# A change to a kernel

A Trainium2 kernel in raw Bass. Each change is traced through the code before it is run; then its result is given, and at the end why.

## The inputs

From the reference program:

~~~python
D_MODEL = 1024
BATCH = 1
SEQ = 256
DEPTH = 2
N_MIXERS = 4
MIXER_WIDTH = D_MODEL // N_MIXERS
D_MIX = N_MIXERS * MIXER_WIDTH
GROUPS_PER_MIXER = 4
GROUP_DIM = MIXER_WIDTH // GROUPS_PER_MIXER
D_IN_PROJ = 8 * MIXER_WIDTH
SCONV_K = 3
SGU_CHUNK = 128
CCONV_K = 31
POOL_WINDOWS = (2, 4, 8, 16)
N_XATTN_HEADS = 4
XATTN_HEAD_DIM = D_MODEL // N_XATTN_HEADS
N_MEM = 256
D_FF = 2816
EPS = 1e-6
kernel_name = "hybrid_parallel_group_macaron_decoder"
_drawn_inputs = setup_inputs
def setup_inputs(seed: int = 0) -> dict:
    key = jax.random.key(seed)
    ks = iter(jax.random.split(key, 32))
    L, D, W = DEPTH, D_MODEL, MIXER_WIDTH
    def nrm(shape, fan_in):
        return jax.random.normal(next(ks), shape, jnp.float32) * (fan_in ** -0.5)
    def gain(shape):
        return 1.0 + 0.02 * jax.random.normal(next(ks), shape, jnp.float32)
    def small(shape):
        return 0.02 * jax.random.normal(next(ks), shape, jnp.float32)
    return {
        "x": jax.random.normal(next(ks), (BATCH, SEQ, D), jnp.float32),
        "mem": jax.random.normal(next(ks), (BATCH, N_MEM, D), jnp.float32),
        "norm_ffn1": gain((L, D)),
        "ffn1_w_in": nrm((L, D, 2 * D_FF), D),
        "ffn1_w_out": nrm((L, D_FF, D), D_FF),
        "norm_mix": gain((L, D)),
        "mix_w_in": nrm((L, D, D_IN_PROJ), D),
        "sconv_w": nrm((L, SCONV_K, W), SCONV_K),
        "sgu_norm_g": gain((L, W)),
        "sgu_w": nrm((L, GROUPS_PER_MIXER, SGU_CHUNK, SGU_CHUNK), SGU_CHUNK),
        "sgu_b": gain((L, GROUPS_PER_MIXER, SGU_CHUNK)),
        "cconv_w": nrm((L, CCONV_K, W), CCONV_K),
        "cconv_ln_g": gain((L, W)),
        "cconv_ln_b": small((L, W)),
        "pool_w": nrm((L, len(POOL_WINDOWS), GROUP_DIM, GROUP_DIM), GROUP_DIM),
        "pool_scale": gain((L, W)),
        "mix_w_out": nrm((L, D_MIX, D), D_MIX),
        "norm_xattn": gain((L, D)),
        "norm_mem": gain((L, D)),
        "xattn_wq": nrm((L, D, D), D),
        "xattn_wkv": nrm((L, D, 2 * D), D),
        "xattn_wo": nrm((L, D, D), D),
        "norm_ffn2": gain((L, D)),
        "ffn2_w_in": nrm((L, D, 2 * D_FF), D),
        "ffn2_w_out": nrm((L, D_FF, D), D_FF),
        "norm_final": gain((D,)),
    }
def setup_inputs(seed=0):
    import zlib
    import numpy as np
    out = dict(_drawn_inputs(seed))
    spreads = {}
    factors = {'norm_ffn1': 4.308,
     'sgu_norm_g': 8.0,
     'sgu_b': 5.839,
     'cconv_ln_g': 8.0,
     'cconv_ln_b': 8.0,
     'pool_scale': 6.34,
     'norm_xattn': 8.0,
     'norm_mem': 8.0,
     'norm_ffn2': 6.785,
     'norm_final': 2.798}
    for name, (base, spread) in spreads.items():
        noise = np.random.default_rng([zlib.crc32(name.encode()), seed]).standard_normal(out[name].shape)
        drawn = base * np.exp(spread * noise) if base else spread * noise
        out[name] = __import__('jax').numpy.asarray(drawn.astype(out[name].dtype))
    for name, factor in factors.items():
        out[name] = (out[name] * factor).astype(out[name].dtype)
    return out
~~~

## The kernel

This version passes the check below. Parts that the changes do not touch are left out, as marked.

~~~python
from contextlib import ExitStack
import concourse.bass as bass
from concourse import mybir
F32 = mybir.dt.float32
F32R = mybir.dt.float32r
ACT = mybir.ActivationFunctionType
ALU = mybir.AluOpType
AX = mybir.AxisListType
P = 128
EPS = 1e-6
SLOTS = 3
GK = 4
GN = 512
B = 32
def trunk_kernel(nc, x, mem, norm_ffn1, ffn1_w_in, ffn1_w_out, norm_mix, mix_w_in, sconv_w, sgu_norm_g,
                 sgu_w, sgu_b, cconv_w, cconv_ln_g, cconv_ln_b, pool_w, pool_scale, mix_w_out, norm_xattn,
                 norm_mem, xattn_wq, xattn_wkv, xattn_wo, norm_ffn2, ffn2_w_in, ffn2_w_out, norm_final, out):
    _, S, D = x.shape
    L, _, FF2 = ffn1_w_in.shape
    FF = FF2 // 2
    T = S // P
    KT = D // P
    FT = FF // P
    W = sconv_w.shape[2]
    HC = W
    FC = FF // HC
    TAPS_A, TAPS_C = sconv_w.shape[1], cconv_w.shape[1]
    HEADS = 4
    HD = D // HEADS
    SCALE = float(HD) ** -0.5
# ... lines 31 to 38 stand in the diff
    U_Q = U_MO + 4
    U_V1 = U_Q + 4
    U_V = (U_V0, U_V1)
# ... lines 42 to 56 stand in the diff
        return [EXTRA[c] for c in range(FC) if (l, f) == (0, 0) and c in EXTRA]
    def layer_turns(l):
        return ([f"start1{t}" for t in range(T)] + chunk_turns(l, 0) + [f"mi1{t}" for t in range(T)]
# ... lines 60 to 64 left out
    T_NO = {key: i + 1 for i, key in enumerate(T_SEQ)}
    def turn_no(l, name):
        return T_NO[l, name]
# ... lines 68 to 73 stand in the diff
    R_SCONV, R_CCONV, R_SGU, R_LNG, R_LNB, R_PS = 0, TAPS_A, TAPS_A + TAPS_C, TAPS_A + TAPS_C + 1, TAPS_A + TAPS_C + 2, TAPS_A + TAPS_C + 3
    N_PAR = 5 * KT + 2 * ROWS_C
    with ExitStack() as ctx:
        def sb(name, shape, dt=F32):
            return ctx.enter_context(nc.sbuf_tensor(name, shape, dt))
        def sem(name):
            return ctx.enter_context(nc.semaphore(name))
        w_raw = sb("w_raw", [P, SLOTS, GK * GN])
        w_hi = sb("w_hi", [P, SLOTS, GK * GN], F32R)
        w_lo = sb("w_lo", [P, SLOTS, GK * GN], F32R)
        xs = sb("xs", [P, T, D])
        xT = sb("xT", [P, KT, 2, S], F32R)
        hT = sb("hT", [P, FT, 2, S], F32R)
        xT_hi, xT_lo = xT[:, :, 0, :], xT[:, :, 1, :]
        hT_hi, hT_lo = hT[:, :, 0, :], hT[:, :, 1, :]
        MEM_KT, Y_KT = 0, KT
# ... lines 90 to 92 left out
        hfeat = kT[:, 4:8, :].rearrange("p (i k) s -> p i (k s)", i=2)
        xblk, xfeat = kT[:, 0:4, :].rearrange("p k s -> p (k s)"), kT[:, 4:8, :].rearrange("p k s -> p (k s)")
        xg = sb("xg", [P, T, GN])
        gate = sb("gate", [P, T, HC])
        hact = sb("hact", [P, T, HC])
# ... lines 98 to 103 stand in the diff
        sgub = sb("sgub", [P, L, 2, P])
        inv_count = sb("inv_count", [P, 2, S])
        ident = sb("ident", [P, P])
# ... lines 107 to 128 left out
        at = 0
        gluT, at = cut(at, 2, PAD_C + S)
        cacc, at = cut(at, 2, S)
        amT, at = cut(at, 2, PAD_A + S)
        aconv, at = cut(at, 2, S)
        zbd, at = cut(at, T, GN)
        wT, at = cut(at, 2, PAD_D + S)
        sumA, at = cut(at, 2, PAD_D + S)
        sumB, at = cut(at, 2, PAD_D + S)
        zuv, at = cut(at, T, GN)
        sg, at = cut(at, 2, S)
        y32 = aconv
        assert at <= ARENA, at
        at = 0
        probs, at = cut(at, HEADS * T, S)
# ... lines 144 to 150 left out
        v_parts = xT.rearrange("p k i s -> p (k i s)").rearrange("p (n i t c) -> p n i t c", n=2, i=2, t=T)
        at = 0
        mem_sb, at = cut(at, T, D)
        rows_g, at = cut(at, D)
        rows_c, at = cut(at, W)
        sgu_raw, at = cut(at, L * 4, P)
# ... lines 157 to 162 stand in the diff
        wp_landed = [[sem(f"w{u}_landed{j}") for j in range(GK)] for u in range(2)]
        piece_hi, piece_lo = [sem(f"piece_hi{u}") for u in range(2)], [sem(f"piece_lo{u}") for u in range(2)]
        sgub_landed = sem("sgub_landed")
        w_landed = [sem(f"w_landed{i}") for i in range(SLOTS)]
        w_split_hi, w_split = sem("w_split_hi"), sem("w_split")
        unit_done = sem("unit_done")
        consts_ready, pads_ready = sem("consts_ready"), sem("pads_ready")
        par_ready, sguT_ready, memT_ready = sem("par_ready"), sem("sguT_ready"), sem("memT_ready")
        turned = sem("turned")
        x_updated, x_squared = sem("x_updated"), sem("x_squared")
        var_ready, rstd_ready = sem("var_ready"), sem("rstd_ready")
        xg_ready, xT_hi_ready, xT_ready = sem("xg_ready"), sem("xT_hi_ready"), sem("xT_ready")
        gate_ready, hact_ready = sem("gate_ready"), sem("hact_ready")
# ... lines 176 to 178 left out
        hT_hi_ready, hT_ready = sem("hT_hi_ready"), sem("hT_ready")
        mT_gained, mT_hi_ready, mT_ready = sem("mT_gained"), sem("mT_hi_ready"), sem("mT_ready")
        glu_ready, gluT_ready, conv_ready = sem("glu_ready"), sem("gluT_ready"), sem("conv_ready")
        conv_begun, aconv_begun = sem("conv_begun"), sem("aconv_begun")
        cgate_ready, ac_ready = sem("cgate_ready"), sem("ac_ready")
        cnorm_ready = sem("cnorm_ready")
        am_ready, amT_ready, zbd_ready, wT_ready = sem("am_ready"), sem("amT_ready"), sem("zbd_ready"), sem("wT_ready")
        zuv_ready, vhat_ready, sgu_done, pooled_ready, pool_done = [
            sem(n) for n in ("zuv_ready", "vhat_ready", "sgu_done", "pooled_ready", "pool_done")]
        y32_ready, y_hi_ready, y_ready = sem("y32_ready"), sem("y_hi_ready"), sem("y_ready")
        mem_scaled = sem("mem_scaled")
        kT_ready, v0_ready, qscale_ready = [sem(n) for n in ("kT_ready", "v0_ready", "qscale_ready")]
        k_hi_ready, k_ready, q_hi_ready, q_ready = [sem(n) for n in ("k_hi_ready", "k_ready", "q_hi_ready", "q_ready")]
        v_hi_ready, v_ready, p_hi_ready = [sem(n) for n in ("v_hi_ready", "v_ready", "p_hi_ready")]
        scores_done, nmax_ready, probs_ready, pT_ready = [sem(n) for n in ("scores_done", "nmax_ready", "probs_ready", "pT_ready")]
        pv_done, pnorm_ready, oT_hi_ready, oT_ready = [
# ... lines 195 to 200 stand in the diff
            return (2 * l + f) * FC + c
        XRUN = 4 * T * B
# ... lines 203 to 210 left out
        class Layer:
            def __init__(self, l):
                self.l = l
            def at(self, per_layer, const):
                return self.l * per_layer + const
        class Steps:
            def __init__(self, eng, s):
                self.eng, self.s, self.n = eng, s, 0
            def mark(self, ins):
                ins.then_inc(self.s, 1)
                self.n += 1
                return self.n
            def wait(self, n):
                self.eng.wait_ge(self.s, n)
            def link(self, ins):
                self.wait(self.mark(ins))
# ... lines 227 to 231 left out
        block = ctx.enter_context(nc.Block())
        @block.sync
        def _(sp):
# ... lines 235 to 247 left out
            def unit(u, at, parts):
                if (at.l, u) in ((0, 0), (0, 1)):
                    return
                sp.wait_ge(w_split, at.at(UNITS, u + 1))
                sp.sem_inc(passed, 1)
                for dst, src in parts:
                    sp.dma_start(dst, src).then_inc(w_landed[u % SLOTS], 16)
            def pair_parts(u, src, l, a, c0, c1):
                dst = w_raw[:, u % SLOTS, :].rearrange("p (k n) -> p k n", k=GK)
                return [(dst[:, :, i * HC:(i + 1) * HC],
                         src[l, :, a:a + GK, c:c + HC])
                        for i, c in enumerate((c0, c1))]
            def wide_parts(u, src, l, a, nk, c):
                h = nk // 2
# ... lines 262 to 267 stand in the diff
                for at_r, src in ((R_SCONV, sconv_w.rearrange("l j c -> (l j) c")), (R_CCONV, cconv_w.rearrange("l j c -> (l j) c")),
                                  (R_SGU, sgu_norm_g), (R_LNG, cconv_ln_g), (R_LNB, cconv_ln_b), (R_PS, pool_scale)):
                    sp.dma_start(rows_c[L * at_r:L * at_r + src.shape[0], :], src).then_inc(rowsc_landed, 16)
            def mem_rows():
                sp.dma_start(mem_sb, mem.rearrange("o (t p) d -> p (o t) d", p=P)).then_inc(mem_landed, 16)
            def spatial():
                sp.dma_start(sgu_raw, sgu_w.rearrange("l h t s -> t (l h) s")).then_inc(sgu_landed, 16)
# ... lines 275 to 277 left out
                sp.wait_ge(pads_ready, 2)
                for f in range(2):
                    sp.dma_start(poolw_all[64 * f:64 * f + 64, :, :, 64 * f:64 * f + 64].rearrange("p l c d -> p (l c) d"),
                                 pool_w.rearrange("l (c f) p d -> f p (l c) d", f=2)[f]).then_inc(poolw_landed, 16)
            def ffn(l, base, src_in, src_out):
                at = Layer(l)
                for c in range(FC):
                    for j in range(2):
                        u = base + 2 * c + j
# ... lines 287 to 296 stand in the diff
                for i, (c0, c1) in enumerate(MI_COLS):
                    for j in range(2):
                        u = U_MI + 2 * i + j
                        unit(u, at, pair_parts(u, v_mi, l, GK * j, c0, c1))
                for base, src, col, halves in ((U_K, v_kv, 0, 2), (U_V0, v_kv, D, 1), (U_MO, v_mo, 0, 2), (U_Q, v_q, 0, 2),
                                               (U_V1, v_kv, D + GN, 1), (U_WO, v_wo, 0, 2)):
# ... lines 303 to 307 left out
            sp.wait_ge(mT_ready, L * 4)
# ... lines 309 to 364 left out
        @block.scalar
        def _(act):
            for j in range(GK):
                act.dma_start(w_raw[:, 0, j * GN:(j + 1) * GN].rearrange("p (c n) -> p c n", c=2),
                              v_f1i[0, :, j, :].rearrange("p (c n) -> p c n", c=2)[:, :, 0:HC]).then_inc(wp_landed[0][j], 16)
# ... lines 370 to 378 stand in the diff
                    piece_hi[u] if j < GK - 1 else w_split_hi, 1)
            def weights_to(u, at):
                while state["next"] <= u and at.l * UNITS + state["next"] < L * UNITS:
                    split_hi(state["next"], at)
                    state["next"] += 1
            def square(src, n, t, before):
# ... lines 385 to 400 left out
            def squares(b, n, at):
                for t in range(T):
                    act.wait_ge(x_updated, at.at(16, T + 4 * b + 2 * n + t + 1))
                    square(xs, n, t, at.at(16, 8 + 4 * b + 2 * n + t))
            def ffn(l, base, f):
                def chunk(c, at):
                    for t in range(T):
                        act.wait_ge(unit_done, at.at(2 * UNITS, 2 * SLOTS + 2 * (base + 2 * c + 1) + t + 1))
# ... lines 409 to 414 stand in the diff
                        act.wait_ge(var_ready, 1)
                        for i in (2 * (c - 3), 2 * (c - 3) + 1):
# ... lines 417 to 433 stand in the diff
                    xT_hi_part(0, 1, 0, at)
                    xT_hi_part(0, 1, 1, at)
                    weights_to(2, at)
                    for i, (n, t) in enumerate(part):
                        act.wait_ge(x_landed[n][t], 16)
                        square(xs, n, t, i)
                    weights_to(3, at)
                    act.wait_ge(rstd_ready, 1)
                else:
                    state["next"] = 2
                    xT_hi_part(0, 1, 0, at)
                    weights_to(2, at)
                    xT_hi_part(0, 1, 1, at)
# ... lines 447 to 455 stand in the diff
                squares(0, 1, at)
                xT_hi_part(1, 1, 0, at)
                weights_to(U_MI + 2, at)
                xT_hi_part(1, 1, 1, at)
                def mT_hi_part(i):
                    if i >= 2:
                        act.wait_ge(mT_ready, at.at(4, i - 1))
                    for k in range(2):
                        g = G_MEM * KT + 2 * i + k
                        act.activation(xg[:, i % 2, k * S:(k + 1) * S], memT[:, 2 * i + k, :], ACT.Copy,
                                       scale=par_all[:, l, g:g + 1]).then_inc(mT_gained, 1)
# ... lines 467 to 487 left out
                for t in range(T):
                    evac(U_MI + 1, t)
                    act.activation(gate[:, t, :], acc[1][t][:, HC:GN], ACT.Sigmoid,
                                   scale=rstd[:, V_MIX, t:t + 1]).then_inc(cgate_ready, 1)
# ... lines 492 to 499 left out
                for t in range(T):
                    evac(U_MI + 3, t)
                    act.activation(gate[:, t, :], acc[2][t][:, 0:HC], ACT.Copy,
                                   scale=rstd[:, V_MIX, t:t + 1]).then_inc(ac_ready, 1)
# ... lines 504 to 508 left out
                for t in range(T):
                    evac(U_MI + 5, t)
                    act.activation(zbd[:, t, :], acc[0][t][:, :], ACT.Copy,
                                   scale=rstd[:, V_MIX, t:t + 1]).then_inc(zbd_ready, 1)
# ... lines 513 to 515 left out
                for t in range(T):
                    evac(U_MI + 7, t)
                    act.activation(zuv[:, t, :], acc[1][t][:, :], ACT.Copy,
                                   scale=rstd[:, V_MIX, t:t + 1]).then_inc(zuv_ready, 1)
# ... lines 520 to 550 left out
                for ct in range(2):
                    o = 5 * KT + ct * ROWS_C
                    ins = act.activation(y32[:, ct, :], tb[TB["norm"]][:, ct * S:(ct + 1) * S], ACT.Silu,
                                         scale=par_all[:, l, o + R_LNG:o + R_LNG + 1], bias=par_all[:, l, o + R_LNB:o + R_LNB + 1])
# ... lines 555 to 612 left out
                def attn_hi(h):
                    act.wait_ge(pv_done, at.at(HEADS, h + 1))
                    act.copy(hT_hi[:, Y_KT + 2 * h:Y_KT + 2 * h + 2, :],
                             acc[OPAIR[h // 2]][h % 2][:, :].rearrange("p (k s) -> p k s", k=2)).then_inc(oT_hi_ready, 1)
# ... lines 617 to 624 left out
                attn_hi(3)
                boundary(U_WO + 1, 2)
# ... lines 627 to 635 stand in the diff
                weights_to(UNITS + 1, at)
                squares(3, 1, at)
        @block.vector
        def _(dve):
            dve.sem_inc(w_split, SLOTS)
            dve.sem_inc(hact_ready, T)
            dve.sem_inc(hT_ready, 1)
            dve.sem_inc(x_updated, T)
            steps = Steps(dve, dve_step)
# ... lines 645 to 653 stand in the diff
                else:
                    dve.wait_ge(w_split_hi, u + 1)
                cols = slice(j * GN, (j + 1) * GN)
                dve.tensor_tensor(w_lo[:, u, cols], w_raw[:, u, cols], w_hi[:, u, cols].bitcast(F32), ALU.subtract).then_inc(
                    piece_lo[u] if j < GK - 1 else w_split, 1)
            def weights_to(u, at):
                while state["next"] <= u and at.l * UNITS + state["next"] < L * UNITS:
                    split_lo(state["next"], at)
                    state["next"] += 1
# ... lines 663 to 677 left out
            def gained(b, n, t, g, name, at, layer):
                dve.wait_ge(turned, turn_no(at.l, name))
                cols = slice(g * KT + 4 * n, g * KT + 4 * n + 4)
# ... lines 681 to 684 left out
            def xT_lo_part(b, n, t, at):
                dve.wait_ge(xT_hi_ready, at.at(16, 4 * b + 2 * n + t + 1))
                cols = slice(t * P, (t + 1) * P)
# ... lines 688 to 692 left out
            for ct in range(2):
                for f in range(2):
                    k = 2 << (2 * ct + f)
                    rows = inv_count[64 * f:64 * f + 64, ct, :]
# ... lines 697 to 701 left out
            src = tb[0][:, 0:KT * L].rearrange("p (k l) -> p l k", k=KT)
# ... lines 703 to 706 left out
            at0 = Layer(0)
# ... lines 708 to 714 left out
            def extra(name):
                dve.wait_ge(turned, turn_no(0, name))
                i = int(name[-1]) if name[-1].isdigit() else 0
                if name == "gains":
                    src = tb[1][:, 0:KT * 5 * L].rearrange("p (k w l) -> p l w k", k=KT, l=L)
# ... lines 720 to 722 left out
                elif name == "rows":
                    src = tb[1][:, 0:2 * L * ROWS_C].rearrange("p (c r) -> p c r", c=2)
# ... lines 725 to 733 left out
                else:
                    dve.tensor_copy(sguT[:, i, :, :].rearrange("p h t -> p (h t)"), tb[1][:, :]).then_inc(sguT_ready, 1)
            def update(b, n, t, u, pair, factor, at):
                dve.wait_ge(unit_done, at.at(2 * UNITS, 2 * SLOTS + 2 * u + t + 1))
                cols = xs[:, t, n * GN:(n + 1) * GN]
                dve.scalar_tensor_tensor(out=cols, in0=acc[pair][t][:, :], scalar=factor, in1=cols,
                                         op0=ALU.mult, op1=ALU.add).then_inc(x_updated, 1)
            def ffn(l, base, f):
                def chunk(c, at):
                    if chunk_no(l, f, c):
                        dve.wait_ge(hblk_ready, chunk_no(l, f, c))
                    for t in range(T):
                        dve.wait_ge(gate_ready, at.at(4 * FC, 2 * FC * f + 2 * c + t + 1))
# ... lines 747 to 752 stand in the diff
                    g = chunk_no(l, f, c)
                    dve.wait_ge(hact_ready, at.at(4 * FC, T + 2 * FC * f + 2 * c + 2))
                    if g >= 2:
                        dve.wait_ge(hfeat_landed[g % 2], hfeat_count(g - 2))
                    if halves_past(g):
                        dve.wait_ge(xfeat_landed, 16 * NBLK * NBLK * halves_past(g))
                    dve.transpose(hblk[:, g % 2, :].rearrange("p (q k t s) -> p t k q s", q=NBLK, k=2, t=T),
# ... lines 760 to 765 stand in the diff
                        variance(V_MEM, steps)
                    if (l, f) == (0, 0) and c == 6:
                        dve.wait_ge(rstd_ready, 2)
                        for t in range(T):
                            dve.tensor_scalar(mem_sb[:, t, :], mem_sb[:, t, :], rstd[:, V_MEM, t:t + 1], None, ALU.mult).then_inc(mem_scaled, 1)
                    if f == 0 and c == 9:
                        steps.link(dve.memset(gluT[:, :, 0:PAD_C], 0.0))
                        steps.link(dve.memset(amT[:, :, 0:PAD_A], 0.0))
                        steps.link(dve.memset(wT[:, :, 0:PAD_D], 0.0))
# ... lines 775 to 790 stand in the diff
                    state["next"] = 2
                if l == 0:
# ... lines 793 to 800 left out
                    variance(V_X, steps)
                else:
                    for t in range(T):
                        gained(0, 1, t, G_FFN1, f"start1{t}", at, l)
# ... lines 805 to 823 stand in the diff
                xT_lo_part(1, 1, 1, at)
                dve.wait_ge(x_squared, at.at(16, 8 + 4))
                variance(V_MIX, steps)
                weights_to(U_MI + 2, at)
                def mT_lo_part(i):
                    kt = slice(MEM_KT + 2 * i, MEM_KT + 2 * i + 2)
                    dve.wait_ge(mT_hi_ready, at.at(4, i + 1))
                    dve.tensor_tensor(hT_lo[:, kt, :], xg[:, i % 2, :].rearrange("p (k s) -> p k s", k=2),
                                      hT_hi[:, kt, :].bitcast(F32), ALU.subtract).then_inc(mT_ready, 1)
                def y_lo(i, kt, buf):
                    dve.wait_ge(y_hi_ready, at.at(4, i + 1))
                    rows = slice(Y_KT + kt, Y_KT + kt + 2)
                    dve.tensor_tensor(hT_lo[:, rows, :], buf, hT_hi[:, rows, :].bitcast(F32), ALU.subtract).then_inc(y_ready, 1)
                taps = {"n": 2, "last": [None, None]}
                def conv_taps(count):
                    if taps["n"] == 2:
                        dve.wait_ge(conv_begun, at.at(1, 1))
                    for i in range(taps["n"], min(taps["n"] + count, 2 * TAPS_C)):
                        j, ct = i // 2, i % 2
                        o = 5 * KT + ct * ROWS_C + R_CCONV + j
                        src, tap = gluT[:, ct, j:j + S], par_all[:, l, o:o + 1]
                        if j > 1:
                            steps.wait(taps["last"][ct])
                        ins = dve.scalar_tensor_tensor(out=cacc[:, ct, :], in0=src, scalar=tap, in1=cacc[:, ct, :],
# ... lines 848 to 876 left out
                last = [None, None]
                for j in range(1, TAPS_A):
                    for ct in range(2):
                        o = 5 * KT + ct * ROWS_C + R_SCONV + j
                        src, tap = amT[:, ct, j:j + S], par_all[:, l, o:o + 1]
                        if j > 1:
                            steps.wait(last[ct])
                        ins = dve.scalar_tensor_tensor(out=aconv[:, ct, :], in0=src, scalar=tap, in1=aconv[:, ct, :],
# ... lines 885 to 908 left out
                halves = [(sumA, 0), (sumB, 1)]
                for s_, f in halves:
                    rows = slice(64 * f, 64 * f + 64)
# ... lines 912 to 1011 left out
                def attn_lo(h):
                    rows = slice(Y_KT + 2 * h, Y_KT + 2 * h + 2)
# ... lines 1014 to 1045 left out
                values_lo(1, 1, acc[VPAIR[1]][1][:, :])
                probs_lo(2)
                probs_lo(3)
                weights_to(U_WO + 2, at)
                attn_lo(2)
                attn_lo(3)
# ... lines 1052 to 1072 stand in the diff
            dve.wait_ge(gf_landed, 16)
            gf = memT[:, 0:4, :].rearrange("p k s -> p (k s)")
            for t in range(T):
                dve.scalar_tensor_tensor(out=xs[:, t, :], in0=xs[:, t, :], scalar=rstd[:, V_X, t:t + 1], in1=gf,
                                         op0=ALU.mult, op1=ALU.mult).then_inc(final_ready, 1)
        @block.tensor
        def _(pe):
            pe.sem_inc(unit_done, 2 * SLOTS)
# ... lines 1081 to 1122 left out
            def first_unit(u, b_n, first, between=None):
# ... lines 1124 to 1133 left out
                pair, slot, k0 = u // 2, u % SLOTS, GK * (u % 2)
# ... lines 1135 to 1159 left out
            def unit(u, at, pair, s_hi, s_lo, k0, first, last, before=None, between=None, order=None, after_two=None):
                pe.wait_ge(w_split, at.at(UNITS, SLOTS + u + 1))
                slot = u % SLOTS
                nk = unit_kt(u)
                for t in range(T):
                    if before:
                        before(t)
                    for i, j in enumerate(order or range(nk)):
                        if after_two and (t, i) == (0, 2):
                            after_two()
                        hi = s_hi[:, k0 + j, t * P:(t + 1) * P]
                        lo = s_lo[:, k0 + j, t * P:(t + 1) * P]
# ... lines 1172 to 1178 stand in the diff
                    if between:
                        between(t)
            def unit_t(u, at, pair, s, k0, first, last, between=None):
                pe.wait_ge(w_split, at.at(UNITS, SLOTS + u + 1))
                slot = u % SLOTS
                for c in range(GN // P):
                    o = acc[pair][c // 2][:, (c % 2) * S:(c % 2 + 1) * S]
                    for j in range(GK):
                        cols = slice(j * GN + c * P, j * GN + (c + 1) * P)
                        hi, lo = s[:, k0 + j, 0, :], s[:, k0 + j, 1, :]
# ... lines 1189 to 1205 left out
            def ffn(l, base, f, first_between):
                at0 = Layer(l)
# ... lines 1208 to 1212 left out
                else:
                    unit(base, at0, 0, xT_hi, xT_lo, 0, True, False, before=xT_wait(b, 0, at0), between=first_between)
                    unit(base + 1, at0, 0, xT_hi, xT_lo, GK, False, True, before=xT_wait(b, 1, at0))
                for c in range(1, FC):
                    if (l, f, c) == (0, 0, 1):
                        first_unit(2, None, True)
                    else:
                        unit(base + 2 * c, at0, c % 3, xT_hi, xT_lo, 0, True, False)
                    unit(base + 2 * c + 1, at0, c % 3, xT_hi, xT_lo, GK, False, True)
# ... lines 1222 to 1233 stand in the diff
                    x_turn(0, 1, 0, "start10", at)
                    ffn(l, U_F1I, 0, lambda t: None if t else x_turn(0, 1, 1, "start11", at))
# ... lines 1236 to 1238 left out
                unit(U_MI, at, 1, xT_hi, xT_lo, 0, True, False, before=xT_wait(1, 0, at),
                     between=lambda t: None if t else x_turn(1, 1, 1, "mi11", at))
                unit(U_MI + 1, at, 1, xT_hi, xT_lo, GK, False, True, before=xT_wait(1, 1, at))
# ... lines 1242 to 1381 left out
~~~

## The check

Each version is built for the chip and then run in the instruction-level simulator with its race detector on. The run must end, and the outputs must be finite and agree with the reference within bounds. A version can fail by a data race, a semaphore race, a deadlock, NaN or inf, wrong values, a read of memory that it has not written, or a refusal by the build. The simulator fills memory that was never written with NaN and refuses most reads of bytes that still belong to an earlier tile.

## Change 1, to the kernel above

~~~diff
--- before.py
+++ after.py
@@ -31,8 +31,15 @@
     assert T == 2 and KT == 8 and FT == 22 and FC == 11 and W == 256 and HD == 256 and L == 2
     U_F1I = 0
     U_F1O = U_F1I + 2 * FC
-    NGO = (FT + GK - 1) // GK
-    U_MI = U_F1O + 2 * NGO
+    SEVEN = 3
+    DOWN = [("rows", 0, 6, 4), ("singles", 0), ("sums", 0), ("rows", 0, 10, 4), ("singles", 1), ("sums", 1), ("rows", 0, 14, 4),
+            ("singles", 2), ("sums", 2), ("rows", 0, 18, 4), ("rows", 1, 6, 4), ("rows", 1, 18, 2), ("rows", 1, 20, 2),
+            ("rows", 1, 10, 4), ("rows", 1, 14, 4)]
+    D_SUMS = [i for i, e in enumerate(DOWN) if e[0] == "sums"]
+    D_LAST = [max(i for i, e in enumerate(DOWN) if e[:2] == ("rows", n)) for n in range(2)]
+    assert sorted(k for e in DOWN if e[:2] == ("rows", 0) for k in range(e[2], e[2] + e[3])) == list(range(2 * SEVEN, FT))
+    assert sorted(k for e in DOWN if e[:2] == ("rows", 1) for k in range(e[2], e[2] + e[3])) == list(range(2 * SEVEN, FT))
+    U_MI = U_F1O + len(DOWN)
     U_K = U_MI + 8
     U_V0 = U_K + 4
     U_MO = U_V0 + 2
@@ -42,15 +49,18 @@
     U_WO = U_V1 + 2
     U_F2I = U_WO + 4
     U_F2O = U_F2I + 2 * FC
-    UNITS = U_F2O + 2 * NGO
+    UNITS = U_F2O + len(DOWN)
     assert UNITS % SLOTS == 0
     A_B, A_C, A_X, B_U, B_V, C_A, C_G, D_W = [W * i for i in range(8)]
     MI_COLS = [(C_A, C_G), (A_C, A_X), (A_B, D_W), (B_U, B_V)]
+    def down(u):
+        for f, base in enumerate((U_F1O, U_F2O)):
+            if base <= u < base + len(DOWN):
+                return f, DOWN[u - base]
+        return None, None
     def unit_kt(u):
-        for base in (U_F1O, U_F2O):
-            if base <= u < base + 2 * NGO and (u - base) % NGO == NGO - 1:
-                return FT - GK * (NGO - 1)
-        return GK
+        f, e = down(u)
+        return e[3] if e and e[0] == "rows" else GK
     part = [(n, t) for n in range(2) for t in range(T)]
     EXTRA = {1: "gains", 2: "rows", 3: "sgu0", 4: "sgu1", 7: "mem0", 8: "mem1", 9: "mem2", 10: "mem3"}
     def chunk_turns(l, f):
@@ -68,6 +78,7 @@
     TB = {name: i % 2 for i, name in enumerate(x for x in layer_turns(1))}
     TB["start00"], TB["start01"] = 1, 0
     F1O_PAIR, F2O_PAIR = (2, 0), (2, 1)
+    SEVEN_PAIR = (1, 0)
     KPAIR, SGU_PAIR, POOL_PAIR, MO_PAIR, QPAIR, SPAIR, VPAIR, OPAIR, WO_PAIR = 2, 0, 1, (1, 2), (0, 1), (2, 1), (0, 0), (2, 0), (1, 2)
     G_FFN1, G_MIX, G_XATTN, G_MEM, G_FFN2 = range(5)
     ROWS_C = TAPS_A + TAPS_C + 4
@@ -98,6 +109,10 @@
         ARENA = 6304
         arena = sb("arena", [P, ARENA])
         sq_junk = arena[:, ARENA - GN:]
+        S_AT = 4608
+        s_sum = [xg[:, 0, :], xg[:, 1, :], arena[:, S_AT:S_AT + GN]]
+        s_parts = [xT[:, 2 * p:2 * p + 2, :, :] for p in range(SEVEN)]
+        shared = xg[:, 0, :]
         par_all = sb("par_all", [P, L, N_PAR])
         poolw_all = sb("poolw_all", [P, L, 2, P])
         sguT = sb("sguT", [P, L, 4, P])
@@ -157,6 +172,8 @@
         cnt_a, at = cut(at, S)
         acc = [[ctx.enter_context(nc.psum_tensor(f"acc{p}{t}", [P, GN], F32)) for t in range(T)] for p in range(3)]
         tb = [ctx.enter_context(nc.psum_tensor(f"turn{b}", [P, GN], F32)) for b in range(2)]
+        def product_banks(f):
+            return {1: tb[0], 5: tb[1], 7: acc[SEVEN_PAIR[f]][0], 6: acc[SEVEN_PAIR[f]][1]}
         mem_landed, rows1_landed, rowsg_landed, rowsc_landed, sgu_landed, poolw_landed, gf_landed = [
             sem(n) for n in ("mem_landed", "rows1_landed", "rowsg_landed", "rowsc_landed", "sgu_landed", "poolw_landed", "gf_landed")]
         x_landed = [[sem(f"x_landed{n}{t}") for t in range(T)] for n in range(2)]
@@ -195,6 +212,8 @@
             sem(n) for n in ("pv_done", "pnorm_ready", "oT_hi_ready", "oT_ready")]
         dve_step = sem("dve_step")
         passed = sem("passed")
+        t_ready, s_sum_ready, s_hi_ready, s_ready, shared_ready = [
+            sem(n) for n in ("t_ready", "s_sum_ready", "s_hi_ready", "s_ready", "shared_ready")]
         final_ready, out_landed = sem("final_ready"), sem("out_landed")
         NBLK, RUN, SHUFFLES = P // B, 2 * T * B, 16
         def chunk_no(l, f, c):
@@ -262,6 +281,8 @@
                 return [(w_raw[:, u % SLOTS, i * h * GN:(i + 1) * h * GN].rearrange("p (k n) -> p k n", k=h),
                          src[l, :, a + i * h:a + (i + 1) * h, c:c + GN])
                         for i in range(2)]
+            def square_parts(u, src, l, a):
+                return [(w_raw[:, u % SLOTS, i * 2 * GN:(i + 1) * 2 * GN], src[l, :, a + i, :]) for i in range(2)]
             def rows():
                 for w, g in ((G_MIX, norm_mix), (G_XATTN, norm_xattn), (G_MEM, norm_mem), (G_FFN2, norm_ffn2)):
                     sp.dma_start(rows_g[L * w:L * w + L, :], g).then_inc(rowsg_landed, 16)
@@ -287,10 +308,15 @@
                         unit(u, at, pair_parts(u, src_in, l, GK * j, c * HC, c * HC + FF))
                         if l == 0 and u in (3, 5, 6):
                             {3: rows, 5: mem_rows, 6: spatial}[u]()
-                for n in range(2):
-                    for j in range(NGO):
-                        u = base + 2 * FC + n * NGO + j
-                        unit(u, at, wide_parts(u, src_out, l, GK * j, unit_kt(u), n * GN))
+                for i, e in enumerate(DOWN):
+                    u = base + 2 * FC + i
+                    if e[0] == "rows":
+                        unit(u, at, wide_parts(u, src_out, l, e[2], e[3], e[1] * GN))
+                    elif e[0] == "singles":
+                        unit(u, at, square_parts(u, src_out, l, 2 * e[1]))
+                    else:
+                        sp.wait_ge(w_split, at.at(UNITS, u + 1))
+                        sp.sem_inc(w_landed[u % SLOTS], 32)
             for l in range(L):
                 at = Layer(l)
                 ffn(l, U_F1I, v_f1i, v_f1o)
@@ -370,9 +396,17 @@
             state = {"next": 0}
             def split_hi(u, at):
                 n = unit_kt(u) * GN
-                act.wait_ge(w_landed[u % SLOTS], at.at(32 * (UNITS // SLOTS), 32 * (u // SLOTS + 1)))
+                f, e = down(u)
+                if e and e[0] == "sums":
+                    act.wait_ge(t_ready, at.at(2 * SEVEN, SEVEN * f + e[1] + 1))
+                else:
+                    act.wait_ge(w_landed[u % SLOTS], at.at(32 * (UNITS // SLOTS), 32 * (u // SLOTS + 1)))
                 act.wait_ge(unit_done, at.at(2 * UNITS, 2 * u + 2))
-                act.copy(w_hi[:, u % SLOTS, 0:n], w_raw[:, u % SLOTS, 0:n]).then_inc(w_split_hi, 1)
+                if e and e[0] == "singles":
+                    act.copy(w_hi[:, u % SLOTS, 0:GN], w_raw[:, u % SLOTS, 0:GN])
+                    act.copy(w_hi[:, u % SLOTS, 2 * GN:n], w_raw[:, u % SLOTS, 2 * GN:n]).then_inc(w_split_hi, 1)
+                else:
+                    act.copy(w_hi[:, u % SLOTS, 0:n], w_raw[:, u % SLOTS, 0:n]).then_inc(w_split_hi, 1)
             def piece(u, j):
                 act.wait_ge(wp_landed[u][j], 16)
                 act.copy(w_hi[:, u, j * GN:(j + 1) * GN], w_raw[:, u, j * GN:(j + 1) * GN]).then_inc(
@@ -409,6 +443,8 @@
                         act.wait_ge(hact_ready, at.at(4 * FC, 2 * FC * f + 2 * c + t + 1))
                         act.activation(gate[:, t, :], acc[c % 3][t][:, 0:HC], ACT.Silu,
                                        scale=rstd[:, V_F2 if f else V_X, t:t + 1]).then_inc(gate_ready, 1)
+                    if c == FC - 1:
+                        sum_hi(0)
                     split_hi(base + 2 * c + 4, at)
                     if (l, f) == (0, 0) and 3 <= c < 5:
                         act.wait_ge(mem_landed, 16)
@@ -417,17 +453,31 @@
                             square(mem_sb, *part[i], 4 + i)
                     if c:
                         hidden_hi(c - 1)
+                    if c == FC - 1:
+                        sum_hi(1)
+                        sum_hi(2)
                     split_hi(base + 2 * c + 5, at)
                 def hidden_hi(c):
                     g = chunk_no(l, f, c)
                     act.wait_ge(hfeat_landed[g % 2], hfeat_count(g))
                     act.copy(hT_hi[:, 2 * c:2 * c + 2, :].rearrange("p k (t a s) -> p k t a s", t=T, a=NBLK),
                              hfeat[:, g % 2, :].rearrange("p (a k t s) -> p k t a s", a=NBLK, k=2, t=T)).then_inc(hT_hi_ready, 1)
+                def sum_hi(p):
+                    at = Layer(l)
+                    act.wait_ge(s_sum_ready, at.at(2 * SEVEN, SEVEN * f + p + 1))
+                    act.wait_ge(unit_done, at.at(2 * UNITS, 2 * SLOTS + 2 * (base + 2 * FC - 1) + 2))
+                    act.copy(s_parts[p][:, :, 0, :], s_sum[p].rearrange("p (a s) -> p a s", a=2)).then_inc(s_hi_ready, 1)
                 for c in range(FC):
                     chunk(c, Layer(l))
                 split_hi(base + 2 * FC + 4, Layer(l))
+                split_hi(base + 2 * FC + 5, Layer(l))
                 hidden_hi(FC - 1)
-                state["next"] = base + 2 * FC + 5
+                state["next"] = base + 2 * FC + 6
+            def shared_half(f, at):
+                u = (U_F1O, U_F2O)[f] + D_SUMS[-1]
+                act.wait_ge(unit_done, at.at(2 * UNITS, 2 * SLOTS + 2 * u + 2))
+                act.wait_ge(s_ready, at.at(2 * SEVEN, SEVEN * f + SEVEN))
+                act.activation(shared, product_banks(f)[1][:, :], ACT.Copy, scale=0.5).then_inc(shared_ready, 1)
             for l in range(L):
                 at = Layer(l)
                 if l == 0:
@@ -447,9 +497,11 @@
                     weights_to(3, at)
                     act.wait_ge(rstd_ready, at.at(6, 2))
                 ffn(l, U_F1I, 0)
-                weights_to(U_F1O + 7, at)
+                weights_to(U_F1O + D_LAST[0] + 1, at)
+                shared_half(0, at)
+                weights_to(U_F1O + D_LAST[0] + 2, at)
                 squares(0, 0, at)
-                weights_to(U_F1O + 11, at)
+                weights_to(U_MI, at)
                 xT_hi_part(1, 0, 0, at)
                 xT_hi_part(1, 0, 1, at)
                 weights_to(U_MI + 1, at)
@@ -627,9 +679,11 @@
                 weights_to(U_F2I + 3, at)
                 act.wait_ge(rstd_ready, at.at(6, 7))
                 ffn(l, U_F2I, 1)
-                weights_to(U_F2O + 7, at)
+                weights_to(U_F2O + D_LAST[0] + 1, at)
+                shared_half(1, at)
+                weights_to(U_F2O + D_LAST[0] + 2, at)
                 squares(3, 0, at)
-                weights_to(U_F2O + 11, at)
+                weights_to(UNITS, at)
                 if l < L - 1:
                     xT_hi_part(4, 0, 0, at)
                     xT_hi_part(4, 0, 1, at)
@@ -645,9 +699,26 @@
             state = {"next": 0}
             def split_lo(u, at):
                 n = unit_kt(u) * GN
+                f, e = down(u)
+                if e and e[0] == "singles":
+                    weight_sums(u, at)
                 dve.wait_ge(w_split_hi, at.at(UNITS, u + 1))
-                dve.tensor_tensor(w_lo[:, u % SLOTS, 0:n], w_raw[:, u % SLOTS, 0:n],
-                                  w_hi[:, u % SLOTS, 0:n].bitcast(F32), ALU.subtract).then_inc(w_split, 1)
+                if e and e[0] == "singles":
+                    dve.tensor_tensor(w_lo[:, u % SLOTS, 0:GN], w_raw[:, u % SLOTS, 0:GN],
+                                      w_hi[:, u % SLOTS, 0:GN].bitcast(F32), ALU.subtract)
+                    dve.tensor_tensor(w_lo[:, u % SLOTS, 2 * GN:n], w_raw[:, u % SLOTS, 2 * GN:n],
+                                      w_hi[:, u % SLOTS, 2 * GN:n].bitcast(F32), ALU.subtract).then_inc(w_split, 1)
+                else:
+                    dve.tensor_tensor(w_lo[:, u % SLOTS, 0:n], w_raw[:, u % SLOTS, 0:n],
+                                      w_hi[:, u % SLOTS, 0:n].bitcast(F32), ALU.subtract).then_inc(w_split, 1)
+            def weight_sums(u, at):
+                w = w_raw[:, u % SLOTS, :].rearrange("p (i j n) -> p i j n", i=2, j=2)
+                s = w_raw[:, (u + 1) % SLOTS, :].rearrange("p (c n) -> p c n", c=4)
+                dve.wait_ge(w_landed[u % SLOTS], at.at(32 * (UNITS // SLOTS), 32 * (u // SLOTS + 1)))
+                dve.wait_ge(w_split, at.at(UNITS, SLOTS + u - 1))
+                steps.link(dve.tensor_tensor(s[:, 0:2, :], w[:, :, 1, :], w[:, 0, :, :], ALU.subtract))
+                steps.link(dve.tensor_tensor(s[:, 2, :], w[:, 1, 1, :], s[:, 0, :], ALU.subtract))
+                dve.tensor_tensor(s[:, 3, :], w[:, 1, 0, :], s[:, 2, :], ALU.subtract).then_inc(t_ready, 1)
             def piece(u, j):
                 if j < GK - 1:
                     dve.wait_ge(piece_hi[u], j + 1)
@@ -747,6 +818,8 @@
                         dve.scalar_tensor_tensor(out=hact[:, t, :], in0=acc[c % 3][t][:, HC:GN],
                                                  scalar=rstd[:, V_F2 if f else V_X, t:t + 1], in1=gate[:, t, :],
                                                  op0=ALU.mult, op1=ALU.mult).then_inc(hact_ready, 1)
+                    if c == FC - 1:
+                        sum_lo(0)
                     split_lo(base + 2 * c + 4, at)
                     if (l, f) == (0, 0) and c in EXTRA:
                         extra(EXTRA[c])
@@ -760,6 +833,9 @@
                                   hact[:, :, :].rearrange("p t (k q s) -> p t k q s", k=2, q=NBLK)).then_inc(hblk_ready, 1)
                     if c:
                         hidden_lo(c - 1)
+                    if c == FC - 1:
+                        sum_lo(1)
+                        sum_lo(2)
                     split_lo(base + 2 * c + 5, at)
                     if (l, f) == (0, 0) and c == 4:
                         dve.wait_ge(x_squared, 8)
@@ -775,16 +851,53 @@
                 def hidden_lo(c):
                     g = chunk_no(l, f, c)
                     dve.wait_ge(hT_hi_ready, g + 1)
+                    if c < SEVEN:
+                        token_sums(c, hfeat[:, g % 2, :].rearrange("p (a k t s) -> p k t a s", a=NBLK, k=2, t=T))
                     rows = slice(2 * c, 2 * c + 2)
                     dve.tensor_tensor(hT_lo[:, rows, :].rearrange("p k (t a s) -> p k t a s", t=T, a=NBLK),
                                       hfeat[:, g % 2, :].rearrange("p (a k t s) -> p k t a s", a=NBLK, k=2, t=T),
                                       hT_hi[:, rows, :].rearrange("p k (t a s) -> p k t a s", t=T, a=NBLK).bitcast(F32),
                                       ALU.subtract).then_inc(hT_ready, 1)
+                def token_sums(p, h):
+                    s = s_sum[p].rearrange("p (i a s) -> p i a s", i=4, a=NBLK)
+                    n = steps.mark(dve.tensor_tensor(s[:, 0, :, :], h[:, 0, 1, :, :], h[:, 1, 1, :, :], ALU.add))
+                    dve.tensor_tensor(s[:, 2, :, :], h[:, 0, 0, :, :], h[:, 0, 1, :, :], ALU.subtract)
+                    steps.wait(n)
+                    steps.link(dve.tensor_tensor(s[:, 1, :, :], s[:, 0, :, :], h[:, 0, 0, :, :], ALU.subtract))
+                    dve.tensor_tensor(s[:, 3, :, :], h[:, 1, 0, :, :], s[:, 1, :, :], ALU.subtract).then_inc(s_sum_ready, 1)
+                def sum_lo(p):
+                    dve.wait_ge(s_hi_ready, Layer(l).at(2 * SEVEN, SEVEN * f + p + 1))
+                    dve.tensor_tensor(s_parts[p][:, :, 1, :], s_sum[p].rearrange("p (a s) -> p a s", a=2),
+                                      s_parts[p][:, :, 0, :].bitcast(F32), ALU.subtract).then_inc(s_ready, 1)
                 for c in range(FC):
                     chunk(c, Layer(l))
                 split_lo(base + 2 * FC + 4, Layer(l))
+                split_lo(base + 2 * FC + 5, Layer(l))
                 hidden_lo(FC - 1)
-                state["next"] = base + 2 * FC + 5
+                state["next"] = base + 2 * FC + 6
+            def shares(f, at):
+                u = (U_F1O, U_F2O)[f] + D_SUMS[-1]
+                m = product_banks(f)
+                dve.wait_ge(unit_done, at.at(2 * UNITS, 2 * SLOTS + 2 * u + 2))
+                halves = [[xs[:, t, n * GN:(n + 1) * GN] for t in range(T)] for n in range(2)]
+                def into_x(n, t, src, scalar):
+                    o = halves[n][t]
+                    if scalar is None:
+                        return steps.mark(dve.tensor_tensor(o, src, o, ALU.add))
+                    return steps.mark(dve.scalar_tensor_tensor(out=o, in0=src, scalar=scalar, in1=o, op0=ALU.mult, op1=ALU.add))
+                def into_shared(i):
+                    steps.link(dve.scalar_tensor_tensor(out=shared, in0=m[i][:, :], scalar=0.5, in1=shared, op0=ALU.mult, op1=ALU.add))
+                into_x(0, 0, m[1][:, :], 0.5)
+                dve.wait_ge(shared_ready, at.at(2, f + 1))
+                into_shared(6)
+                n = into_x(1, 0, shared, None)
+                into_shared(7)
+                into_x(0, 1, shared, None)
+                k = into_x(1, 1, shared, None)
+                steps.wait(n)
+                into_x(1, 0, m[5][:, :], 0.5)
+                steps.wait(k)
+                steps.wait(into_x(1, 1, m[5][:, :], 0.5))
             for l in range(L):
                 at = Layer(l)
                 if l:
@@ -805,19 +918,20 @@
                         xT_lo_part(0, 1, t, at)
                 weights_to(3, at)
                 ffn(l, U_F1I, 0)
-                weights_to(U_F1O + 7, at)
-                update(0, 0, 0, U_F1O + 5, F1O_PAIR[0], 0.5, at)
-                update(0, 0, 1, U_F1O + 5, F1O_PAIR[0], 0.5, at)
+                weights_to(U_F1O + D_LAST[0] + 1, at)
+                shares(0, at)
+                weights_to(U_F1O + D_LAST[0] + 2, at)
+                update(0, 0, 0, U_F1O + D_LAST[0], F1O_PAIR[0], 0.5, at)
+                update(0, 0, 1, U_F1O + D_LAST[0], F1O_PAIR[0], 0.5, at)
                 for t in range(T):
                     x_blocks(2 * l, t)
-                weights_to(U_F1O + 11, at)
+                weights_to(U_MI, at)
                 gained_blocks(2 * l, G_MIX)
                 xT_lo_part(1, 0, 0, at)
                 xT_lo_part(1, 0, 1, at)
-                weights_to(U_MI, at)
-                update(0, 1, 0, U_F1O + 11, F1O_PAIR[1], 0.5, at)
+                update(0, 1, 0, U_F1O + D_LAST[1], F1O_PAIR[1], 0.5, at)
                 weights_to(U_MI + 1, at)
-                update(0, 1, 1, U_F1O + 11, F1O_PAIR[1], 0.5, at)
+                update(0, 1, 1, U_F1O + D_LAST[1], F1O_PAIR[1], 0.5, at)
                 gained(1, 1, 0, G_MIX, "mi10", at, l)
                 xT_lo_part(1, 1, 0, at)
                 gained(1, 1, 1, G_MIX, "mi11", at, l)
@@ -1052,21 +1166,22 @@
                 boundary(U_WO + 1, 2, G_FFN2, "f2in", WO_PAIR, V_F2, 1.0)
                 weights_to(U_F2I + 3, at)
                 ffn(l, U_F2I, 1)
-                weights_to(U_F2O + 7, at)
-                update(3, 0, 0, U_F2O + 5, F2O_PAIR[0], 0.5, at)
-                update(3, 0, 1, U_F2O + 5, F2O_PAIR[0], 0.5, at)
+                weights_to(U_F2O + D_LAST[0] + 1, at)
+                shares(1, at)
+                weights_to(U_F2O + D_LAST[0] + 2, at)
+                update(3, 0, 0, U_F2O + D_LAST[0], F2O_PAIR[0], 0.5, at)
+                update(3, 0, 1, U_F2O + D_LAST[0], F2O_PAIR[0], 0.5, at)
                 if l < L - 1:
                     for t in range(T):
                         x_blocks(2 * l + 1, t)
-                weights_to(U_F2O + 11, at)
+                weights_to(UNITS, at)
                 if l < L - 1:
                     gained_blocks(2 * l + 1, G_FFN1)
                     xT_lo_part(4, 0, 0, at)
                     xT_lo_part(4, 0, 1, at)
-                weights_to(UNITS, at)
-                update(3, 1, 0, U_F2O + 11, F2O_PAIR[1], 0.5, at)
+                update(3, 1, 0, U_F2O + D_LAST[1], F2O_PAIR[1], 0.5, at)
                 weights_to(UNITS + 1, at)
-                update(3, 1, 1, U_F2O + 11, F2O_PAIR[1], 0.5, at)
+                update(3, 1, 1, U_F2O + D_LAST[1], F2O_PAIR[1], 0.5, at)
                 dve.wait_ge(x_squared, at.at(16, 8 + 16))
                 variance(V_X, steps)
             dve.wait_ge(rstd_ready, 2 + 6 * L)
@@ -1172,7 +1287,7 @@
                         wh = w_hi[:, slot, j * GN:(j + 1) * GN]
                         wl = w_lo[:, slot, j * GN:(j + 1) * GN]
                         o = acc[pair][t][:, :]
-                        pe.matmul(o, hi, wh, start=(first and i == 0), stop=False)
+                        pe.matmul(o, hi, wh, start=((first is True or first == ("tile", t)) and i == 0), stop=False)
                         pe.matmul(o, hi, wl, start=False, stop=False)
                         ins = pe.matmul(o, lo, wh, start=False, stop=(last and i == nk - 1))
                     ins.then_inc(unit_done, 1)
@@ -1222,12 +1337,47 @@
                     if (l, f) == (0, 0) and c in EXTRA:
                         extra(EXTRA[c])
                 pairs = F2O_PAIR if f else F1O_PAIR
-                for n in range(2):
-                    for j in range(NGO):
-                        u = base + 2 * FC + n * NGO + j
+                m = product_banks(f)
+                def block(o, u, at_w, stationary, first, last):
+                    hi, lo = stationary
+                    cols = slice(at_w * GN, (at_w + 1) * GN)
+                    pe.matmul(o, hi, w_hi[:, u % SLOTS, cols], start=first, stop=False)
+                    pe.matmul(o, hi, w_lo[:, u % SLOTS, cols], start=False, stop=False)
+                    return pe.matmul(o, lo, w_hi[:, u % SLOTS, cols], start=False, stop=last)
+                def tile(k, t):
+                    return [hT[:, k, i, t * P:(t + 1) * P] for i in range(2)]
+                def token_sum(p, i):
+                    return [s_parts[p][:, i // 2, q, (i % 2) * P:(i % 2 + 1) * P] for q in range(2)]
+                def singles(u, p):
+                    first, last = p == 0, p == SEVEN - 1
+                    pe.wait_ge(w_split, at0.at(UNITS, SLOTS + u + 1))
+                    if first:
+                        pe.wait_ge(hact_ready, at0.at(4 * FC, T + 2 * FC * f + 2 * FC))
+                        if (l, f) == (0, 0):
+                            pe.wait_ge(memT_ready, 4)
+                    block(m[1][:, :], u, 0, tile(2 * p, 0), first, last).then_inc(unit_done, 1)
+                    block(acc[pairs[0]][0][:, :], u, 2, tile(2 * p + 1, 0), False, False)
+                    pe.wait_ge(s_ready, at0.at(2 * SEVEN, SEVEN * f + p + 1))
+                    block(acc[pairs[1]][0][:, :], u, 3, token_sum(p, 3), first, False).then_inc(unit_done, 1)
+                def sums(u, p):
+                    first, last = p == 0, p == SEVEN - 1
+                    pe.wait_ge(w_split, at0.at(UNITS, SLOTS + u + 1))
+                    block(m[5][:, :], u, 0, token_sum(p, 0), first, last)
+                    block(m[7][:, :], u, 1, token_sum(p, 2), first, last).then_inc(unit_done, 1)
+                    block(m[6][:, :], u, 2, token_sum(p, 1), first, last)
+                    block(acc[pairs[0]][1][:, :], u, 3, tile(2 * p + 1, 1), False, False).then_inc(unit_done, 1)
+                for i, e in enumerate(DOWN):
+                    u = base + 2 * FC + i
+                    if e[0] == "rows":
+                        n, k0 = e[1], e[2]
                         if n == 0:
-                            pe.wait_ge(hT_ready, at0.at(2 * FC, 1 + FC * f + min(2 * j + 2, FC)))
-                        unit(u, at0, pairs[n], hT_hi, hT_lo, GK * j, j == 0, j == NGO - 1)
+                            pe.wait_ge(hT_ready, at0.at(2 * FC, 1 + FC * f + (k0 + e[3]) // 2))
+                        opening = i == min(x for x, y in enumerate(DOWN) if y[:2] == ("rows", n))
+                        unit(u, at0, pairs[n], hT_hi, hT_lo, k0, opening and (("tile", 1) if n else True), i == D_LAST[n])
+                    elif e[0] == "singles":
+                        singles(u, e[1])
+                    else:
+                        sums(u, e[1])
             for l in range(L):
                 at = Layer(l)
                 if l:
~~~

### Trace

1. Hunks in order.
 - DOWN replaces 2*NGO units with 15. `down`/`unit_kt` are rewritten.
 - SEVEN_PAIR is added. `s_sum` aliases xg and arena 4608:5120, `s_parts` aliases xT, and `shared` aliases xg[:,0,:].
 - `product_banks` uses tb[0], tb[1] and acc[SEVEN_PAIR[f]].
 - Five semaphores are added.
 - SP gains `square_parts` and a bare `sem_inc(w_landed, 32)`.
 - ACT gains the t_ready wait, partial copies, `sum_hi` and `shared_half`.
 - DVE gains `weight_sums`, `token_sums`, `sum_lo` and `shares`.
 - PE gains `("tile", t)` starts, `singles` and `sums`.

2. Algebra. Let A11=h[0,t0], A12=h[1,t0], A21=h[0,t1], A22=h[1,t1]. `token_sums` gives s0=A21+A22, s2=A11-A21, s1=s0-A11, s3=A12-s1. `weight_sums`: `w[:, :, 1, :]` is (B12,B22) and `w[:, 0, :, :]` is (B11,B12), so s0=B12-B11, s1=B22-B12, s2=B22-s0, s3=B21-s2. Products: m1=A11·B11, m5=s0·(B12-B11), m7=(A11-A21)(B22-B12), m6=s1·s2. Direct terms: A12·B21 to (t0,n0), s3·B22 to (t0,n1), A22·(B21-s2) to (t1,n0). `shares` adds m1 to (t0,n0), m1+m6+m5 to (t0,n1), m1+m6+m7 to (t1,n0), and all four to (t1,n1). These are Winograd's identities, signs included. The factor 0.5 is applied once to each bank; `shared` is already halved and is added with plain ADD.

3. Layout. s_sum is four 128-blocks. The copy puts block i at `s_parts[p][:, i // 2, 0, (i % 2) * P...]`, which `token_sum` reads. Token order (a s) equals hT's. Singles blocks 0, 2 and 3 are split; block 1 is never multiplied.

4. Accumulation starts. rows(0,6,4) opens both tiles of pairs[0] before singles(0) adds with start False. singles(0) opens acc[pairs[1]][0]; rows(1,6,4) uses ("tile",1), so it opens only t=1. m banks open at p=0. Each is its own bank, so no start clears another group's bits.

5. Coverage. Rows 6..21 appear once per n by the two asserts, and 0..5 come from p=0..2. D_SUMS=[2,5,8], D_LAST=[9,14]. UNITS grows by 6, so modulo 3 holds. Rows waits are 5, 7, 9, 11 chunks; singles p need chunks 0..2, already covered by the first wait of 5.

6. Weight slots. For singles u, DVE writes w_raw slot (u+1)%3 after `w_split >= SLOTS+u-1`, meaning unit u-2, the previous holder, is split. No DMA targets that slot for unit u+1. SP adds 32 only after `w_split >= u+1` (unit u-2 of its own numbering base, i.e. three units before), so earlier DMA increments have landed. Correction on numbering: w_split starts at 3, so u+1 means units through u-3 are split; the same slot is empty. ACT waits t_ready at 6l+3f+p+1 for a sums unit, matching three increments per ffn.

7. Could `passed` now come up short? Sums units skip it: 15-3=12 increments, as before. Any waiter stands in left-out lines; the printed ones show none.

8. Progress. In chunk 10 ACT runs sum_hi(0), split(U+2), hidden(9), sums 1 and 2, split(U+3); then U+4, U+5, hidden(10), with DVE in the same order. Split U+5 needs unit U+2 done, which needs s_ready 1 and w_split of U+2, both earlier. rows(0,18,4) is index 9 and waits on hidden(10), issued after U+5. singles(0) in (0,0) waits memT_ready 4; mem3 is turned by PE before DOWN and consumed by DVE in chunk 10. No cycle. state next=base+28 agrees with splits through +27.

9. xT reuse. Does s_parts overwrite a stationary operand? `sum_hi` waits unit_done 6+2*(base+21)+2, the last input unit. Later xT_hi writes follow updates that wait unit U+9, beyond the last sums at U+8.

10. xg and arena. token_sums(0) writes xg in chunk 1, after DVE passed the xT parts. Arena mixer cuts: 572, 1084, 1600, 2112, 3136, 3680, 4224, 4768, 5792, 6304 (PAD_D=16 fits). 4608:5120 overlaps sumB and zuv, both used after ffn1; chunk 9 memsets touch only gluT, amT and wT pads. sq_junk starts at 5792. In layer 0 sgu_raw ends at 4352 and cnt_a at 4608, where the third s_sum begins. `shared` is written after s_ready 6l+3f+3, so sum_lo(0) has read xg.

11. PSUM reuse. Chunk 10 used pair 1, which is m7/m6 for f=0. singles(0) waits hact_ready T+2FC·f+2FC, so every gate and hact read is over. U_MI reopens pair 1 only behind `xT_wait`, which depends on DVE work after `shares`. Turns into tb follow x_updated, likewise after `shares`.

12. DVE dependencies. T sums are linked; s1 waits n; s3 follows a link. In shares, shared after m6 and m7 is linked, (1,0) waits n, (1,1) waits k, and the final mark covers all. into_shared(7) rewrites shared after into_x(1,0) has begun reading it: a write after read on one engine with no wait between them, likely accepted by the check.

13. Two engines on tb[0]. `into_x(0, 0, m[1][:, :], 0.5)` stands before `dve.wait_ge(shared_ready...)`, and ACT's `shared_half` reads the same bank. Both wait for unit U+8 only. The Trainium skill's PSUM page says even ScalarE-read with VectorE-read on one bank and quadrant collides. Nothing semaphoric separates them. Timing: both first handle U+10. ACT copies 2048 elements, about 1.9 µs after U+7 is done; U+8's 12 matmuls take about 2.6 µs, then ACT reads 512 for about 0.6 µs, ending near 3.2. DVE starts its 2048-element subtract only after ACT's copy, near 1.9, and needs over 2.1 µs, arriving past 4. The reads likely do not overlap, and two reads change no data. Open: whether read against read is reported.

14. Operands. DVE reads at most one PSUM tensor per instruction in `shares`. The two-row unit gives h=1 in wide_parts. square_parts moves 1024 columns twice, 32 increments.

15. Weighing. Algebra, counts, slots and progress close. The riskiest new access is the unordered pair of tb[0] reads in step 13. No line closes it; only the preceding U+10 split keeps them apart in time. Other new accesses are closed, the strongest being xT, by `sum_hi`'s unit_done wait. The forecast is a pass, with a PSUM bank conflict as the main alternative.

Verdict before the run: it passes the check (chance of passing: 69 in 100).

### Result

The version failed with a data race.

~~~text
PsumBankConflict: PSUM bank conflict (core 0): DVE READ(turn0) and the earlier Activation READ(turn0) both use PSUM bank 6, partitions 0-31, and nothing orders them: the earlier instruction is Activation instruction #95 and engine DVE is only synchronized with Activation instructions through #94.
Prior Instruction I-2038 : ACT Activation wait:S[s_ready]>=3 out=[dt.float32@xg_set:[[1024, 128], [1, 512]]] in=[dt.float32@turn0_set:[[512, 128], [1, 512]], 0, 0.5, 0] func=ActivationFunctionType.Copy  update:S[shared_ready]++1
Current Instruction I-3616 : DVE TensorScalarPtr wait:S[unit_done]>=68 out=[dt.float32@xs_set:[[2048, 128], [1, 512]]] in=[dt.float32@turn0_set:[[512, 128], [1, 512]], 0.5, dt.float32@xs_set:[[2048, 128], [1, 512]]] op0=AluOpType.mult reverse0=False op1=AluOpType.add reverse1=False apply_transpose=False is_tensor_scalar_addr=False is_scalar_tensor_tensor=True is_tensor_tensor_scan=False negate_second_output=False  update:S[dve_step]++1
~~~

## Trying a fix

Step 13 found it: ACT #95 is `shared_half`, DVE's reader `into_x(0, 0, m[1][:, :], 0.5)`, and turn0 is tb[0]. Both await U+8; 68 = 6 + 2·30 + 2. The repair must order the readers; the existing `shared_ready` wait does so once moved above that read.

~~~diff
--- before.py
+++ after.py
@@ -888,6 +888,6 @@
                 def into_shared(i):
                     steps.link(dve.scalar_tensor_tensor(out=shared, in0=m[i][:, :], scalar=0.5, in1=shared, op0=ALU.mult, op1=ALU.add))
+                dve.wait_ge(shared_ready, at.at(2, f + 1))
                 into_x(0, 0, m[1][:, :], 0.5)
-                dve.wait_ge(shared_ready, at.at(2, f + 1))
                 into_shared(6)
                 n = into_x(1, 0, shared, None)
~~~

`shared_ready` is raised by the ACT read itself, so DVE now reads tb[0] after it in all four calls of `shares`. No count changes, and ACT needs nothing from `shares` before that increment, so no cycle arises. The other product banks are read by DVE alone. Still untested are the rewrite of `shared` by `into_shared(7)` after a read on the same engine, the arena overlap in later phases and the left-out lines; a pass is more likely. Chance of passing: 77 in 100.

The patched version passed the check.

The run confirms that ordering DVE's read after ACT's suffices for the check; the patched version was not run on a chip. The patch cures the fault: in all four calls of `shares` the first read of `tb[0]` now follows the ACT copy. It rules out only the overlap of DVE's m1 read with that copy, which is the fault itself; the rest of the change stays.

## Why change 1 failed

The deciding rule, from the message and the Trainium skill's PSUM page, is that two engines on one bank and quadrant need an order, even when both only read. Before the change DVE's `update` alone read the down-projection's results, and in `chunk` the `gate_ready` wait put DVE's read behind ACT's.

A chip can be harmed: overlapping ScalarE and VectorE reads raise `PSUM_COLLISION` and mostly return wrong data. Whether these two reads overlap on a chip was not measured.

The trace in hindsight. Step 13 found the exact pair, wrote "Nothing semaphoric separates them", and then excused it by estimated durations. It took "two reads change no data" as an argument, although the page it cited says that colliding readers mostly get wrong data. The simulator did meet ACT's read first, as estimated, and still objected because "nothing orders them". Its "Both wait for unit U+8 only" also leaves out ACT's wait on `s_ready`; DVE raises that count in `sum_lo`, before `shares`, so it does not order the two reads. Step 15 repeated that no line closes the pair and still forecast a pass.

Step 12 closed the reuse of `shared` without a semaphore: `into_shared(7)` rewrites it after `n = into_x(1, 0, shared, None)` with no wait on `n`. The patched version keeps those lines and passed, so the check accepts that write after a read on one engine. For these two instructions the outcome that step 12 expected of the check holds.

To carry over. When a change lets two engines access one PSUM bank and quadrant, even only to read it, look for a semaphore wait, or a chain of waits, that puts one access after the other. A producer count that both wait for does not supply that order, and neither do estimated durations.
